# A change to a kernel

A Trainium2 kernel in Tile for eight cores. Each change is traced through the code before it is run; then its result is given, and at the end why.

## The inputs

From the reference program:

~~~python
D_MODEL = 1024
BATCH = 1
SEQ = 1024
DEPTH = 1
DEC_BATCH = 1
DEC_SEQ = 4096
PAST_LEN = 128
HEAD_DIM = 64
N_HEADS = 8
KV_HEADS = 2
GROUP = N_HEADS // KV_HEADS
D_ATTN = N_HEADS * HEAD_DIM
D_KV = KV_HEADS * HEAD_DIM
D_CONV = D_MODEL // 2
CONV_GROUPS = 8
D_MIX = D_ATTN + D_CONV
WINDOW = 128
BLOCK = 128
KEY_SPAN = BLOCK + 2 * WINDOW
CONV_K = 31
CONV_PAD = (CONV_K - 1) // 2
PROJ_WIDTH = D_ATTN + 2 * D_KV + D_ATTN + 2 * D_CONV + D_CONV
SPLITS = (D_ATTN, D_ATTN + D_KV, D_ATTN + 2 * D_KV, 2 * D_ATTN + 2 * D_KV,
          2 * D_ATTN + 2 * D_KV + 2 * D_CONV)
EPS = 1e-6
NEG = -1e30
kernel_name = "hymba_swa_conformer_encoder"
_drawn_inputs = setup_float32
def setup_float32(seed: int = 0) -> dict:
    key = jax.random.key(0)
    ks = jax.random.split(key, 12)
    f32 = jnp.float32
    x_prompt = jax.random.normal(ks[0], (BATCH, SEQ, D_MODEL), f32)
    x_sample = jax.random.normal(ks[1], (DEC_BATCH, DEC_SEQ, D_MODEL), f32)
    norm_g = 1.0 + 0.02 * jax.random.normal(ks[2], (DEPTH, D_MODEL), f32)
    w_in = jax.random.normal(ks[3], (DEPTH, D_MODEL, PROJ_WIDTH), f32) * D_MODEL ** -0.5
    attn_sink = 0.5 * jax.random.normal(ks[4], (DEPTH, N_HEADS), f32)
    dw_w = jax.random.normal(ks[5], (DEPTH, CONV_K, D_CONV), f32) * CONV_K ** -0.5
    dw_b = 0.02 * jax.random.normal(ks[6], (DEPTH, D_CONV), f32)
    conv_ln_g = 1.0 + 0.02 * jax.random.normal(ks[7], (DEPTH, D_CONV), f32)
    conv_ln_b = 0.02 * jax.random.normal(ks[8], (DEPTH, D_CONV), f32)
    w_out = jax.random.normal(ks[9], (DEPTH, D_MIX, D_MODEL), f32) * D_MIX ** -0.5
    final_g = 1.0 + 0.02 * jax.random.normal(ks[10], (D_MODEL,), f32)
    return {"x_prompt": x_prompt, "x_sample": x_sample, "norm_g": norm_g, "w_in": w_in,
            "attn_sink": attn_sink, "dw_w": dw_w, "dw_b": dw_b, "conv_ln_g": conv_ln_g,
            "conv_ln_b": conv_ln_b, "w_out": w_out, "final_g": final_g}
def setup_float32(seed=0):
    import zlib
    import numpy as np
    out = dict(_drawn_inputs(seed))
    spreads = {}
    factors = {'norm_g': 6.787,
     'attn_sink': 8.0,
     'dw_b': 18.662,
     'conv_ln_g': 34.932,
     'conv_ln_b': 35.617,
     'final_g': 8.497}
    for name, (base, spread) in spreads.items():
        noise = np.random.default_rng([zlib.crc32(name.encode()), seed]).standard_normal(out[name].shape)
        drawn = base * np.exp(spread * noise) if base else spread * noise
        out[name] = __import__('jax').numpy.asarray(drawn.astype(out[name].dtype))
    for name, factor in factors.items():
        out[name] = (out[name] * factor).astype(out[name].dtype)
    return out
def setup_inputs():
    return {k: jnp.asarray(v).astype(jnp.bfloat16) for k, v in setup_float32(0).items()}
~~~

## The kernel

This version passes the check below.

~~~python
import numpy as np
from concourse import bass, mybir
from concourse.libnrt import PhysicalAddress
from concourse.replica_groups import get_dma_mask_from_physical, logical_to_physical_core_id
BF = mybir.dt.bfloat16
F32 = mybir.dt.float32
ACT = mybir.ActivationFunctionType
ALU = mybir.AluOpType
D = 1024
NB = 5
T = NB * 128
EPS = 1e-6
SEG = (0, 544)
PADT = 704
GROUPS = [list(range(8))]
def input_shard_spec():
    ax = ("core_a", "core_b", "hbm")
    return {"x_prompt": (None, ax, None), "x_sample": (None, ax, None)}
def _tables():
    q = np.arange(128)[:, None]
    j = np.arange(384)[None, :]
    dist = np.abs(q - j + 128)
    far = np.where(dist <= 128, dist, 1e33).astype(np.float32)
    stack = (np.arange(128)[:, None] % 32 == np.arange(32)[None, :]).astype(np.float32)
    ident = np.eye(128, dtype=np.float32)
    edge = np.zeros((8, 2), np.float32)
    edge[0, 0] = 1e33
    edge[7, 1] = 1e33
    return ident, far, stack, edge
def kernel(tc, ins, outs):
    nc = tc.nc
    V, G, A, PE, SP = nc.vector, nc.gpsimd, nc.scalar, nc.tensor, nc.sync
    ident_np, far_np, stack_np, edge_np = _tables()
    ident_d = nc.inline_tensor(ident_np, "k_ident")
    far_d = nc.inline_tensor(far_np, "k_far")
    stack_d = nc.inline_tensor(stack_np, "k_stack")
    edge_d = nc.inline_tensor(edge_np, "k_edge")
    w_in = ins["w_in"][0]
    w_out_d = ins["w_out"][0]
    pid = nc.partition_id()
    from contextlib import ExitStack
    from itertools import chain, repeat
    with ExitStack() as top:
        a = top.enter_context(tc.sbuf_pool(name="a", bufs=1))
        ov = top.enter_context(tc.sbuf_pool(name="ov", bufs=1))
        wk = top.enter_context(tc.sbuf_pool(name="wk", bufs=2))
        psum = top.enter_context(tc.psum_pool(name="ps", bufs=2))
        top.enter_context(tc.manual_schedule(engines={nc.gpsimd.engine}))
        x = a.tile([128, NB, D], BF, name="x")
        mixT = a.tile([128, 8, T], BF, name="mixT")
        w_out = a.tile([128, 8, D], BF, name="w_out")
        fg = a.tile([128, D], BF, name="fg")
        ident = a.tile([128, 128], BF, name="ident")
        mhalf = a.tile([128, 8], F32, name="mhalf")
        gate = a.tile([128, 8, T], BF, name="gate")
        qT = a.tile([128, 4, T], BF, name="qT")
        kv = a.tile([128, 2, 9, 128], BF, name="kv")
        def over(shape, dt, name, offset):
            return ov.tile(shape, dt, name=name, offset=offset)
        h2 = over([128, 4, PADT], BF, "h2", 97792)
        hT = over([128, 8, T], BF, "hT", 75264)
        identf = over([128, 128], F32, "identf", 74752)
        kvr = over([128, 10, 768], BF, "kvr", 54272)
        her = over([128, 10, 256], BF, "her", 16384)
        V.memset(mixT[:, 0, 0:512], 0.0)
        dw = over([32, 512], BF, "dw", 72704)
        V.memset(dw[:], 0.0)
        A.dma_start(out=identf[:], in_=ident_d[:, :])
        ng = a.tile([128, 8], BF, name="ng")
        G.dma_start(out=ng[:], in_=ins["norm_g"][0].rearrange("(k p) -> p k", p=128))
        for tb in range(4):
            SP.dma_start(out=x[:, tb, :], in_=ins["x_sample"][0, tb * 128:(tb + 1) * 128, :])
        SP.dma_start(out=x[:, 4, :], in_=ins["x_prompt"][0])
        w = {}
        offs = {"kv": (512, 256, 16384), "u": (1280, 1024, 0), "ga": (768, 512, 37888), "q": (0, 512, 21504),
                "gc": (2304, 512, 46080)}
        for name, (c0, n, off) in offs.items():
            w[name] = over([128, 8, n], BF, "w_" + name, off)
        pieces = [("u", 512, 512, 2), ("u", 0, 512, 2), ("ga", 0, 512, 4),
                  ("gc", 0, 512, 8)]
        SP.dma_start(out=w["kv"][:], in_=w_in[:, 512:768].rearrange("(k p) n -> p k n", p=128))
        for k in (0, 4):
            SP.dma_start(out=w["q"][:, k:k + 4, :], in_=w_in[k * 128:(k + 4) * 128, 0:512].rearrange("(k p) n -> p k n", p=128))
        far = over([128, 384], F32, "far", 69632)
        SP.dma_start(out=far[:], in_=far_d[:, :])
        SP.dma_start(out=dw[0:31, :], in_=ins["dw_w"][0])
        prm = a.tile([128, 3, 4], BF, name="prm")
        for i, nm in enumerate(("dw_b", "conv_ln_g", "conv_ln_b")):
            SP.dma_start(out=prm[:, i, :], in_=ins[nm][0].rearrange("(b p) -> p b", p=128))
        sinkb = a.tile([128, 8], BF, name="sinkb")
        SP.dma_start(out=sinkb[:], in_=ins["attn_sink"][0:1, :].broadcast_to([128, 8]))
        stackf = a.tile([128, 32], F32, name="stackf")
        SP.dma_start(out=stackf[:], in_=stack_d[:, :])
        for name, h, m, kk in pieces:
            c0 = offs[name][0]
            for k in range(0, 8, kk):
                SP.dma_start(out=w[name][:, k:k + kk, h:h + m],
                             in_=w_in[k * 128:(k + kk) * 128, c0 + h:c0 + h + m].rearrange("(k p) n -> p k n", p=128))
        SP.dma_start(out=w_out[:], in_=w_out_d.rearrange("(k p) n -> p k n", p=128))
        V.memset(mhalf[:], -0.5)
        for s in (0, 9):
            V.memset(kvr[:, s, :], 0.0)
        V.memset(h2[:, :, 542:544], 0.0)
        V.memset(h2[:, :, 702:704], 0.0)
        he = a.tile([128, 4, 4, 16], BF, name="he")
        V.memset(he[:], 0.0)
        onesm = a.tile([128, 128], BF, name="onesm")
        V.memset(onesm[:], 1.0 / 512)
        ones1 = a.tile([128, 128], BF, name="ones1")
        V.memset(ones1[:], 1.0)
        V.tensor_copy(ident[:], identf[:])
        ident4 = a.tile([128, 128], BF, name="ident4")
        V.tensor_scalar(ident4[:], identf[:], 4.0, None, ALU.mult)
        ngf = a.tile([128, 8], F32, name="ngf")
        V.tensor_copy(ngf[:], ng[:])
        ss = a.tile([128, NB], F32, name="ss")
        rr = a.tile([128, NB], F32, name="rr")
        kp = psum.tile([128, 512], F32, name="kp", tag="s", bufs=3)
        vp = psum.tile([128, 512], F32, name="vp", tag="s", bufs=3)
        kvp = psum.tile([128, 2, 128], F32, name="kvp", tag="s", bufs=3)
        xn, tp = {}, {}
        def square(tb):
            junk = wk.tile([128, D], BF, name="junk", tag="t1")
            A.activation(junk[:], x[:, tb, :], ACT.Square, scale=1.0 / 32, accum_out=ss[:, tb:tb + 1])
            G.tensor_scalar(ss[:, tb:tb + 1], ss[:, tb:tb + 1], EPS, 0.0, ALU.add, ALU.add)
            G.tensor_tensor(rr[:, tb:tb + 1], ss[:, tb:tb + 1], mhalf[:, 0:1], ALU.pow)
        def normed(tb):
            xn[tb] = wk.tile([128, D], BF, name="xn", tag="t2")
            V.tensor_scalar(xn[tb][:], x[:, tb, :], rr[:, tb:tb + 1], None, ALU.mult)
            tp[tb] = psum.tile([128, 8, 128], BF, name="tp", tag="t")
            for k in range(8):
                PE.transpose(tp[tb][:, k, :], xn[tb][:, k * 128:(k + 1) * 128], ident[:])
        def moved(tb):
            tok = slice(tb * 128, (tb + 1) * 128)
            n = 8 if tb < 2 else 5
            V.tensor_tensor(hT[:, 0:n, tok], tp[tb][:, 0:n, :], ngf[:, 0:n].unsqueeze(2).broadcast_to([128, n, 128]),
                            ALU.mult)
            for k in range(n, 8):
                A.mul(hT[:, k, tok], tp[tb][:, k, :], ngf[:, k:k + 1])
        def keys(tb):
            tok = slice(tb * 128, (tb + 1) * 128)
            ko = kp[:, tok] if tb < 4 else kvp[:, 0, :]
            vo = vp[:, tok] if tb < 4 else kvp[:, 1, :]
            for k in range(8):
                PE.matmul(ko, w["kv"][:, k, 0:128], hT[:, k, tok], start=k == 0, stop=k == 7)
            for k in range(8):
                PE.matmul(vo, hT[:, k, tok], w["kv"][:, k, 128:256], start=k == 0, stop=k == 7)
        dve_order = ExitStack()
        dve_order.enter_context(tc.manual_schedule(engines={nc.vector.engine}))
        with tc.manual_schedule(engines={nc.tensor.engine}):
            for tb in range(NB):
                square(tb)
            warm = psum.tile([128, 512], F32, name="warm", tag="p", bufs=1)
            for _ in range(9):
                PE.matmul(warm[:], mixT[:, 0, 0:128], mixT[:, 0, 0:512], start=True, stop=True)
            normed(0)
            PE.matmul(warm[:], mixT[:, 0, 0:128], mixT[:, 0, 0:512], start=True, stop=True)
            normed(1)
            for _ in range(2):
                PE.matmul(warm[:], mixT[:, 0, 0:128], mixT[:, 0, 0:512], start=True, stop=True)
            for tb in range(NB):
                moved(tb)
                if tb + 2 < NB:
                    normed(tb + 2)
                keys(tb)
        wq2 = over([128, 8, 4, 2, 64], BF, "wq2", 29696)
        for g in range(2):
            V.tensor_copy(wq2[:, :, :, g, :], w["q"][:, :, g * 256:(g + 1) * 256].rearrange("p k (i n) -> p k i n", i=4))
        A.copy(kv[:, 0, 1:5, :].rearrange("p b t -> p (b t)"), kp[:])
        A.copy(kv[:, 1, 1:5, :].rearrange("p b t -> p (b t)"), vp[:])
        A.copy(kv[:, :, 7, :], kvp[:])
        kve = a.tile([128, 2, 3, 128], BF, name="kve")
        for e, s in enumerate((7, 4, 1)):
            V.tensor_copy(kve[:, :, e, :], kv[:, :, s, :])
        edge = a.tile([128, 2], F32, name="edge")
        G.dma_start(out=edge[:], in_=edge_d[bass.ds(pid, 1), :].broadcast_to([128, 2]))
        G.dma_start(out=fg[:], in_=ins["final_g"][None, :].broadcast_to([128, D]))
        bias = [over([128, 8, 384], BF, "bias0", 85504), over([128, 8, 384], BF, "bias1", 91648),
                over([128, 8, 384], BF, "bias2", 103424), over([128, 8, 384], BF, "bias3", 109568)]
        def build_bias(v):
            fv = far
            if v:
                fv = over([128, 384], F32, "farv%d" % v, 71168)
                G.tensor_copy(fv[:], far[:])
                if v & 1:
                    G.tensor_scalar(fv[:, 0:128], far[:, 0:128], edge[:, 0:1], 0.0, ALU.add, ALU.add)
                if v & 2:
                    G.tensor_scalar(fv[:, 256:384], far[:, 256:384], edge[:, 1:2], 0.0, ALU.add, ALU.add)
            for h in range(8):
                G.tensor_scalar(bias[v][:, h, :], fv[:], -(2.0 ** -(h + 1)), 0.0, ALU.mult, ALU.add)
        build_bias(0)
        with tc.collective(replica_groups=GROUPS, shared_outs=[kvr[:]], sems=1) as cc:
            inc = cc.remote_dma_broadcast_einops(kvr[:, 1:9, :], kve[:].rearrange("p a b c -> p (a b c)"),
                                                 remote_sem=cc.sems[0], repeat="R p f -> S p R f")
            cc.wait_inc(cc.sems[0], inc, acquire=[kvr[:]])
        prmf = a.tile([128, 3, 4], F32, name="prmf")
        hprm = a.tile([128, 3, 4], F32, name="hprm")
        sink = a.tile([128, 8], F32, name="sink")
        nsink = a.tile([128, 8], F32, name="nsink")
        stack = a.tile([128, 32], BF, name="stack")
        wst = a.tile([128, 16, 8], BF, name="wst")
        wc = a.tile([128, 128, 32], BF, name="wc")
        def params():
            V.tensor_copy(prmf[:], prm[:])
            V.tensor_scalar(hprm[:], prm[:], 0.5, None, ALU.mult)
            V.tensor_copy(sink[:], sinkb[:])
            V.tensor_scalar(nsink[:], sinkb[:], -1.0, None, ALU.mult)
            V.tensor_copy(stack[:], stackf[:])
            dwT = over([32, 16, 32], BF, "dwT", 73728)
            V.transpose(dwT[:].rearrange("p a b -> p (a b)"), dw[:])
            for j in range(4):
                V.tensor_scalar(wst[32 * j:32 * j + 32, :, :], dwT[:, :, j::4], 0.5, None, ALU.mult)
        def build_wc():
            G.tensor_tensor(wc[:], stack[:].unsqueeze(1).broadcast_to([128, 128, 32]),
                            wst[:].rearrange("p a k -> p (a k)").unsqueeze(2).broadcast_to([128, 128, 32]), ALU.mult)
        def banks(tags):
            while True:
                yield from tags
        def proj(wt, c0, big, small, late=False):
            for k in range(8):
                lhsT = wt[:, k, c0:c0 + 128]
                PE.matmul(big, lhsT, hT[:, k, 0:512], start=k == 0, stop=k == 7)
                if not late:
                    PE.matmul(small, lhsT, hT[:, k, 512:640], start=k == 0, stop=k == 7)
                yield
            if late:
                for k in range(8):
                    PE.matmul(small, wt[:, k, c0:c0 + 128], hT[:, k, 512:640], start=k == 0, stop=k == 7)
                yield
        BUFS = {"m": 2, "p": 1, "s": 3, "t": 2}
        def bank(tag):
            return psum.tile([128, 512], F32, name="bk_" + tag, tag=tag, bufs=BUFS[tag])
        def gates(nm, tags):
            o = 0 if nm == "ga" else 4
            for i in range(4):
                pb = bank(next(tags))
                for k in range(8):
                    PE.matmul(pb[:], w[nm][:, k, i * 128:(i + 1) * 128], hT[:, k, 0:512], start=k == 0, stop=k == 7)
                    yield
                tg = wk.tile([128, 512], BF, name="tg")
                A.activation(tg[:], pb[:], ACT.Tanh, scale=0.5)
                V.scalar_tensor_tensor(gate[:, o + i, 0:512], tg[:], 1.0, pb[:], ALU.add, ALU.mult)
            pp = bank("p")
            for i in range(4):
                for k in range(8):
                    PE.matmul(pp[:, i * 128:(i + 1) * 128], w[nm][:, k, i * 128:(i + 1) * 128], hT[:, k, 512:640],
                              start=k == 0, stop=k == 7)
                    if k % 4 == 3:
                        yield
            tg = wk.tile([128, 512], BF, name="tg")
            A.activation(tg[:], pp[:], ACT.Tanh, scale=0.5)
            V.scalar_tensor_tensor(gate[:, o:o + 4, 512:640], tg[:].rearrange("p (i t) -> p i t", i=4), 1.0,
                                   pp[:].rearrange("p (i t) -> p i t", i=4), ALU.add, ALU.mult)
        def drain(gen):
            for _ in gen:
                pass
        params()
        dve_order.close()
        def queries():
            qp = bank("p")
            for i in range(4):
                qb = bank("m")
                yield from proj(wq2[:].rearrange("p k i g n -> p k (i g n)"), i * 128, qb[:], qp[:, i * 128:(i + 1) * 128])
                A.mul(qT[:, i, 0:512], qb[:], 0.125)
            A.mul(qT[:, :, 512:640], qp[:].rearrange("p (i t) -> p i t", i=4), 0.125)
        done, ungated = set(), []
        bias_of = (bias[1], bias[0], bias[0], bias[2], bias[3])
        def attention(tb, fill):
            bt = bias_of[tb]
            fill = iter(fill) if isinstance(fill, tuple) else repeat(fill)
            s0 = tb if tb < 4 else 6
            tok = slice(tb * 128, (tb + 1) * 128)
            nm_ = wk.tile([128, 8], F32, name="nm_")
            sm = wk.tile([128, 8], F32, name="sm")
            av = wk.tile([128, 8, 64], F32, name="av", bufs=1)
            def scores(i):
                ps = []
                for g in range(2):
                    sp_ = psum.tile([128, 384], F32, name="sp_", tag="s", bufs=3)
                    PE.matmul(sp_[:], qT[64 * g:64 * g + 64, i, tok],
                              kv[64 * g:64 * g + 64, 0, s0:s0 + 3, :].rearrange("p a t -> p (a t)"),
                              start=True, stop=True)
                    ps.append(sp_)
                out = []
                for g in range(2):
                    h = 4 * g + i
                    V.tensor_tensor_reduce(ps[g][:], ps[g][:], bt[:, h, :], -1.0, nsink[:, h:h + 1],
                                           ALU.add, ALU.min, nm_[:, h:h + 1])
                    p = wk.tile([128, 384], BF, name="p", bufs=4)
                    A.activation(p[:], ps[g][:], ACT.Exp, bias=nm_[:, h:h + 1], scale=-1.0, accum_out=sm[:, h:h + 1])
                    out.append(p)
                return out
            nxt = scores(0)
            yield next(fill)
            for i in range(4):
                cur = nxt
                if i < 3:
                    nxt = scores(i + 1)
                yield next(fill)
                ptv = psum.tile([128, 512], F32, name="ptv", tag="t", bufs=2)
                pt = ptv[:].bitcast(BF)
                for g in range(2):
                    for kb in range(3):
                        c = (g * 3 + kb) * 128
                        PE.transpose(pt[:, c:c + 128], cur[g][:, kb * 128:(kb + 1) * 128], ident[:])
                pts = wk.tile([128, 2, 3, 128], BF, name="pts")
                (V.tensor_copy if i % 2 else A.copy)(pts[:].rearrange("p g k t -> p (g k t)"), pt[:, 0:768])
                yield next(fill)
                if i == 3:
                    es = wk.tile([128, 8], F32, name="es")
                    V.tensor_tensor(es[:], nm_[:], sink[:], ALU.add)
                    A.activation(es[:], es[:], ACT.Exp)
                    den = wk.tile([128, 8], F32, name="den")
                    V.tensor_tensor(den[:], es[:], sm[:], ALU.add)
                    V.tensor_scalar(den[:], den[:], 0.5, None, ALU.mult)
                    rd = wk.tile([128, 8], F32, name="rd")
                    V.reciprocal(rd[:], den[:])
                for g in range(2):
                    for kb in range(3):
                        PE.matmul(ptv[:, 384 + 64 * g:448 + 64 * g], pts[:, g, kb, :],
                                  kv[:, 1, s0 + kb, 64 * g:64 * g + 64], start=kb == 0, stop=kb == 2)
                A.copy(av[:, i::4, :], ptv[:, 384:512].rearrange("p (g d) -> p g d", g=2))
            ao = wk.tile([128, 8, 64], BF, name="ao")
            V.tensor_tensor(ao[:], av[:], rd[:].unsqueeze(2).broadcast_to([128, 8, 64]), ALU.mult)
            yield 2 * next(fill)
            aoT = psum.tile([128, 4, 128], BF, name="aoT", tag="t", bufs=2)
            for i in range(4):
                PE.transpose(aoT[:, i, :], ao[:].rearrange("p h d -> p (h d)")[:, i * 128:(i + 1) * 128], ident[:])
            if "ga" in done:
                V.tensor_tensor(mixT[:, 0:4, tok], aoT[:], gate[:, 0:4, tok], ALU.mult)
            else:
                V.tensor_copy(mixT[:, 0:4, tok], aoT[:])
                ungated.append(tok)
        hc = over([128, 4, T], BF, "hc", 97792)
        def conv_mm(pb, b, k, c):
            for q in range(4):
                PE.matmul(pb(slice(32 * q, 32 * q + 32)), wc[:, (4 * b + q) * 8 + k, :], st[:, b, q, c[0] + 4 * k:c[1] + 4 * k],
                          start=k == 0, stop=k == 7, tile_position=(0, 32 * q))
        def conv_a():
            for b in range(4):
                pb = bank("m")
                for k in range(8):
                    conv_mm(lambda r: pb[r, 0:384], b, k, (0, 384))
                    yield
                A.activation(hc[:, b, 0:384], pb[:, 0:384], ACT.Identity, bias=prmf[:, 0, b:b + 1])
        def conv_b():
            for b in range(4):
                pb = bank("m")
                for o, c in ((0, 384), (128, 544)):
                    for k in range(8):
                        conv_mm(lambda r: pb[r, o:o + 128], b, k, (c, c + 128))
                        if k % 2:
                            yield
                A.activation(hc[:, b, 384:640], pb[:, 0:256], ACT.Identity, bias=prmf[:, 0, b:b + 1])
        rbs = a.tile([128, T], BF, name="rbs")
        def conv_norm(c0, c1, waits):
            n = c1 - c0
            for _ in range(waits[0]):
                yield
            pn = bank("p")
            for b in range(4):
                PE.matmul(pn[:, 0:n], onesm[:], hc[:, b, c0:c1], start=b == 0, stop=b == 3)
            sq = over([128, 4, n], BF, "sq%d" % c0, 94208 if c0 else 37888)
            for b in range(4):
                V.tensor_tensor(hc[:, b, c0:c1], hc[:, b, c0:c1], pn[:, 0:n], ALU.subtract)
                (A.activation(sq[:, b, :], hc[:, b, c0:c1], ACT.Square) if b % 2 == 0 else
                 G.tensor_tensor(sq[:, b, :], hc[:, b, c0:c1], hc[:, b, c0:c1], ALU.mult))
            for _ in range(waits[1]):
                yield
            nb = n // 128
            for t in range(nb):
                for b in range(4):
                    PE.matmul(pn[:, n + t:n + t + 1], sq[:, b, t * 128:(t + 1) * 128], onesm[:, 0:1],
                              start=b == 0, stop=b == 3)
            ve = wk.tile([128, 8], F32, name="ve")
            V.tensor_scalar(ve[:, 0:nb], pn[:, n:n + nb], EPS, None, ALU.add)
            rs = wk.tile([128, 8], F32, name="rs")
            G.tensor_tensor(rs[:, 0:nb], ve[:, 0:nb], mhalf[:, 0:nb], ALU.pow)
            dg = wk.tile([128, 3, 128], BF, name="dg")
            for t in range(nb):
                V.tensor_scalar(dg[:, t, :], ident[:], rs[:, t:t + 1], None, ALU.mult)
            for _ in range(waits[2]):
                yield
            PE.matmul(pn[:, 0:n], ones1[:], dg[:, 0:nb, :].rearrange("p a t -> p (a t)"), start=True, stop=True)
            A.copy(rbs[:, c0:c1], pn[:, 0:n])
        def conv_out(t0, n):
            z0 = wk.tile([128, 4, n], BF, name="z0", tag="t1")
            tz = wk.tile([128, 4, n], BF, name="tz", tag="t2")
            V.tensor_tensor(z0[:], hc[:, :, t0:t0 + n], rbs[:, t0:t0 + n].unsqueeze(1).broadcast_to([128, 4, n]), ALU.mult)
            for b in range(4):
                A.activation(tz[:, b, :], z0[:, b, :], ACT.Tanh, scale=hprm[:, 1, b:b + 1], bias=hprm[:, 2, b:b + 1])
                V.tensor_scalar(z0[:, b, :], z0[:, b, :], prmf[:, 1, b:b + 1], prmf[:, 2, b:b + 1], ALU.mult, ALU.add)
            for b in (0, 2):
                (G if b else V).tensor_tensor(z0[:, b:b + 2, :], z0[:, b:b + 2, :], gate[:, 4 + b:6 + b, t0:t0 + n], ALU.mult)
                V.scalar_tensor_tensor(mixT[:, 4 + b:6 + b, t0:t0 + n], tz[:, b:b + 2, :], 1.0, z0[:, b:b + 2, :],
                                       ALU.add, ALU.mult)
        ev = {tb: (22528 + 14336 * n, "e%d" % tb) for n, tb in enumerate((1, 2, 0, 3, 4))}
        cnt = [0]
        P2P = (1, 2, 0, 4, 3)
        NEAR, FAR = (0, 64, 128), (0, 32, 64, 128)
        def along(g, h):
            for _ in g:
                next(h, None)
                yield 1
            drain(h)
        last = ExitStack()
        slots = {}
        def open_last():
            for tb in P2P:
                slots[tb] = over([128, 7, D], BF, ev[tb][1], ev[tb][0])
            slots["cc"] = last.enter_context(tc.collective(replica_groups=GROUPS,
                                                           shared_outs=[slots[tb][:] for tb in P2P], sems=5 * (len(NEAR) + len(FAR) - 2)))
        def send(tb, o):
            every, cc = slots[tb], slots["cc"]
            for arm in tc.SwitchCoreId([mybir.EngineType.Pool], n=128):
                rank = arm.logical % 8
                root = arm.logical - rank
                dst = [logical_to_physical_core_id(root + r, arm.node_id_4) for r in range(8)]
                to = PhysicalAddress.from_phys(dst[0], node_id=arm.node_id_4)
                masks = [get_dma_mask_from_physical(d, dst[0]) for d in dst]
                if rank == 0:
                    cc.wait_entry_barrier(synchronizes=[every[:]])
                for sem, rows, ranks in parts(tb):
                    if rank in ranks:
                        cc.remote_dma(every[rows, rank - 1, :], o[rows, :], remote_sem=cc.sems[sem], pid=to.pnc,
                                      routing_id=to.rid, dma_engine_mask=masks[rank])
                    if rank == 0:
                        cc.wait_inc(cc.sems[sem], sum(masks[r].bit_count() for r in ranks),
                                    acquire=[every[rows, ranks[0] - 1:ranks[-1], :]])
            return every
        def parts(tb):
            at = P2P.index(tb)
            cuts = [(r, a, b) for r, c in ((range(1, 4), NEAR), (range(4, 8), FAR)) for a, b in zip(c, c[1:])]
            return [(len(cuts) * at + n, slice(a, b), r) for n, (r, a, b) in enumerate(cuts)]
        def output(tb, tg=("m", "m"), step=1):
            n_ = cnt[0]
            cnt[0] += 1
            o = over([128, D], BF, "o%d" % tb, 109568 + 2048 * n_ if n_ < 3 else 103424 + 2048 * (n_ - 3))
            s2 = wk.tile([128, 4], F32, name="s2")
            ps = [bank(t) for t in tg]
            for n in range(2):
                PE.matmul(ps[n][:], ident4[:], x[:, tb, n * 512:(n + 1) * 512], start=True, stop=False)
                yield
            for k0 in (0, 4):
                for n in range(2):
                    for k in range(k0, k0 + 4):
                        PE.matmul(ps[n][:], mixT[:, k, tb * 128:(tb + 1) * 128], w_out[:, k, n * 512:(n + 1) * 512],
                                  start=False, stop=k == 7)
                        if k % step == step - 1:
                            yield
            for n in range(2):
                junk = wk.tile([128, 512], BF, name="junk2")
                A.activation(junk[:], ps[n][:], ACT.Square, scale=1.0 / 32, accum_out=s2[:, n:n + 1])
            G.tensor_scalar(s2[:, 2:3], s2[:, 0:1], s2[:, 1:2], 16 * EPS, ALU.add, ALU.add)
            G.tensor_tensor(s2[:, 3:4], s2[:, 2:3], mhalf[:, 0:1], ALU.pow)
            V.scalar_tensor_tensor(o[:, 0:512], ps[0][:], s2[:, 3:4], fg[:, 0:512], ALU.mult, ALU.mult)
            A.activation(o[:, 512:1024], ps[1][:], ACT.Copy, scale=s2[:, 3:4])
            V.tensor_tensor(o[:, 512:1024], o[:, 512:1024], fg[:, 512:1024], ALU.mult)
            if tb < 4:
                dst = outs[1][0].rearrange("(r b p) f -> b p r f", r=8, b=4)[tb]
            else:
                dst = outs[0][0].rearrange("(r p) f -> p r f", r=8)
            G.dma_start(out=dst[:, 0, :], in_=o[:], cond=pid == 0)
            every = send(tb, o)
            for _, rows, ranks in parts(tb):
                SP.dma_start(out=dst[rows, ranks[0]:ranks[-1] + 1, :], in_=every[rows, ranks[0] - 1:ranks[-1], :],
                             cond=pid == 0)
        def mix(main, filler):
            for n in main:
                for _ in range(n):
                    next(filler, None)
        def seq(*gens):
            for g in gens:
                for _ in g:
                    yield 1
        for s in (0, 9):
            V.memset(her[:, s, :], 0.0)
        def conv_in():
            for b in range(4):
                if b % 2 == 0:
                    pp = bank("p")
                    pv = pp[:].rearrange("p (b e t) -> p b e t", b=2, e=2)
                gb, vb = bank("m"), bank("m")
                yield from proj(w["u"], 512 + b * 128, gb[:], pv[:, b % 2, 0, :], b % 2 == 0)
                tg = wk.tile([128, 512], BF, name="tg")
                A.activation(tg[:], gb[:], ACT.Tanh, scale=0.5)
                yield from proj(w["u"], b * 128, vb[:], pv[:, b % 2, 1, :])
                V.scalar_tensor_tensor(h2[:, b, 15:527], tg[:], 1.0, vb[:], ALU.add, ALU.mult)
                if b % 2:
                    tg = wk.tile([128, 512], BF, name="tg")
                    tp_ = tg[:, 0:256].rearrange("p (b t) -> p b t", b=2)
                    A.activation(tp_, pv[:, :, 0, :], ACT.Tanh, scale=0.5)
                    V.scalar_tensor_tensor(h2[:, b - 1:b + 1, 559:687], tp_, 1.0, pv[:, :, 1, :], ALU.add, ALU.mult)
            for e, o in enumerate((559, 15, 687 - 15, 527 - 15)):
                V.tensor_copy(he[:, :, e, 0:15], h2[:, :, o:o + 15])
        top.enter_context(tc.manual_schedule(engines={nc.tensor.engine}))
        coll = ExitStack()
        cc = coll.enter_context(tc.collective(replica_groups=GROUPS, shared_outs=[her[:]], sems=1))
        build_bias(1)
        kvr6 = kvr[:].rearrange("p s (a e t) -> p s a e t", a=2, e=3)
        G.tensor_copy(kv[:, :, 0, :], kvr6[:, bass.ds(pid, 1), :, 1, :].squeeze(1))
        G.tensor_copy(kv[:, :, 6, :], kvr6[:, bass.ds(pid, 1), :, 0, :].squeeze(1))
        G.tensor_copy(kv[:, :, 5, :], kvr6[:, bass.ds(pid + 2, 1), :, 2, :].squeeze(1))
        G.tensor_copy(kv[:, :, 8, :], kvr6[:, bass.ds(pid + 2, 1), :, 0, :].squeeze(1))
        build_bias(3)
        build_bias(2)
        build_wc()
        st = over([128, 4, 4, PADT], BF, "st", 0)
        def exchange():
            inc = cc.remote_dma_broadcast_einops(her[:, 1:9, :], he[:].rearrange("p a b c -> p (a b c)"),
                                                 remote_sem=cc.sems[0], repeat="R p f -> S p R f")
            cc.wait_inc(cc.sems[0], inc, acquire=[her[:]])
            coll.close()
            her6 = her[:].rearrange("p s (b e t) -> p s b e t", b=4, e=4)
            G.tensor_copy(h2[:, :, 544:559], her6[:, bass.ds(pid, 1), :, 2, 0:15].squeeze(1))
            G.tensor_copy(h2[:, :, 0:15], her6[:, bass.ds(pid, 1), :, 3, 0:15].squeeze(1))
            G.tensor_copy(h2[:, :, 687:702], her6[:, bass.ds(pid + 2, 1), :, 0, 0:15].squeeze(1))
            G.tensor_copy(h2[:, :, 527:542], her6[:, bass.ds(pid + 2, 1), :, 1, 0:15].squeeze(1))
            for q in range(4):
                for j in range(4):
                    (SP if j % 2 else G).dma_start(out=st[32 * j:32 * j + 32, :, q, 0:PADT - 3],
                                                   in_=h2[32 * q:32 * q + 32, :, j:j + PADT - 3])
        def stream():
            yield from queries()
            yield from conv_in()
            exchange()
            yield from gates("ga", banks(("m",)))
            done.add("ga")
            for tok in ungated:
                G.tensor_tensor(mixT[:, 0:4, tok], mixT[:, 0:4, tok], gate[:, 0:4, tok], ALU.mult)
            yield from conv_a()
            yield from along(conv_b(), conv_norm(0, 384, (5, 14, 10)))
            yield from along(gates("gc", banks(("m",))), conv_norm(384, 640, (3, 11, 8)))
            conv_out(128, 256)
            open_last()
            yield from output(1, step=4)
            conv_out(0, 128)
            yield from output(2, ("p", "s"))
            conv_out(384, 256)
            yield from output(0)
            yield from output(4, ("s", "s"))
        f = stream()
        for _ in range(9):
            next(f)
        mix(chain(attention(1, (9, 6, 5, 5, 5, 4, 4, 3, 3, 3)), *(attention(tb, n) for tb, n in ((2, 5), (0, 5), (4, 7), (3, 5)))), f)
        drain(f)
        drain(output(3, ("t", "t")))
        last.close()
~~~

## The check

Each version is built for the chip and then run in the instruction-level simulator with its race detector on. The run must end, and the outputs must be finite and agree with the reference within bounds. A version can fail by a data race, a semaphore race, a deadlock, NaN or inf, wrong values, a read of memory that it has not written, or a refusal by the build. The simulator fills memory that was never written with NaN and refuses most reads of bytes that still belong to an earlier tile. Tile gives a tile its slot at its first write; tiles of one tag take their slots in the order in which the code first writes them, while other ready work may be reordered; a deadlock over slots is found when the kernel is built.

## Change 1, to the kernel above

~~~diff
--- before.py
+++ after.py
@@ -231,6 +231,9 @@
         def bank(tag):
             return psum.tile([128, 512], F32, name="bk_" + tag, tag=tag, bufs=BUFS[tag])
         def gates(nm, tags):
+            yield from gates_sample(nm, tags)
+            yield from gates_prompt(nm, "p")
+        def gates_sample(nm, tags):
             o = 0 if nm == "ga" else 4
             for i in range(4):
                 pb = bank(next(tags))
@@ -240,7 +243,9 @@
                 tg = wk.tile([128, 512], BF, name="tg")
                 A.activation(tg[:], pb[:], ACT.Tanh, scale=0.5)
                 V.scalar_tensor_tensor(gate[:, o + i, 0:512], tg[:], 1.0, pb[:], ALU.add, ALU.mult)
-            pp = bank("p")
+        def gates_prompt(nm, tag):
+            o = 0 if nm == "ga" else 4
+            pp = bank(tag)
             for i in range(4):
                 for k in range(8):
                     PE.matmul(pp[:, i * 128:(i + 1) * 128], w[nm][:, k, i * 128:(i + 1) * 128], hT[:, k, 512:640],
@@ -431,7 +436,8 @@
         def parts(tb):
             at = P2P.index(tb)
             cuts = [(r, a, b) for r, c in ((range(1, 4), NEAR), (range(4, 8), FAR)) for a, b in zip(c, c[1:])]
-            return [(len(cuts) * at + n, slice(a, b), r) for n, (r, a, b) in enumerate(cuts)]
+            order = (0, 2, 1, 3, 4) if at < 2 else range(5)
+            return [(len(cuts) * at + n, slice(a, b), r) for n, (r, a, b) in ((n, cuts[n]) for n in order)]
         def output(tb, tg=("m", "m"), step=1):
             n_ = cnt[0]
             cnt[0] += 1
@@ -530,14 +536,15 @@
                 G.tensor_tensor(mixT[:, 0:4, tok], mixT[:, 0:4, tok], gate[:, 0:4, tok], ALU.mult)
             yield from conv_a()
             yield from along(conv_b(), conv_norm(0, 384, (5, 14, 10)))
-            yield from along(gates("gc", banks(("m",))), conv_norm(384, 640, (3, 11, 8)))
+            yield from along(gates_sample("gc", banks(("m",))), conv_norm(384, 640, (3, 11, 8)))
             conv_out(128, 256)
             open_last()
             yield from output(1, step=4)
             conv_out(0, 128)
             yield from output(2, ("p", "s"))
+            yield from output(0)
+            yield from gates_prompt("gc", "p")
             conv_out(384, 256)
-            yield from output(0)
             yield from output(4, ("s", "s"))
         f = stream()
         for _ in range(9):
~~~

### Trace

1. The diff, hunk by hunk.
- `gates` becomes a wrapper over `gates_sample(nm, tags)` (tag "m" banks, `gate[:, o+i, 0:512]`) and `gates_prompt(nm, "p")` (tag "p" bank, `gate[:, o:o+4, 512:640]`).
- `gates_prompt` defines its own `o` and takes `bank(tag)`.
- `parts` returns its entries in order 0, 2, 1, 3, 4 for the first two blocks of `P2P`.
- `stream` keeps only `gates_sample("gc")` beside `conv_norm(384, 640)`. `output(0)` moves ahead of `conv_out(384, 256)`, and `gates_prompt("gc", "p")` goes between them, after `open_last()`.

2. Does the split lose anything for "ga"? `yield from gates("ga", ...)` still runs both halves, giving 32 + 8 = 40 yields, with the same `o`, shapes and bank. It is identical.

3. Does the new order in `parts` mismatch semaphores? The cuts are (1..3, 0:64), (1..3, 64:128), (4..7, 0:32), (4..7, 32:64), (4..7, 64:128). The index `len(cuts) * at + n` still comes from n itself, so block 1 uses 0, 2, 1, 3, 4 and block 2 uses 5, 7, 6, 8, 9. Sender and rank 0 call the same function, and there are 5 * (3 + 4 - 2) = 25 semaphores. The SP copies read the same rows and ranks. Only the order of waits changes, so this closes.

4. Does `conv_norm(384, 640)` still finish? Its waits are 3 + 11 + 8 = 22, against 32 yields of `gates_sample`, and `along` drains the rest. Its `pn` in tag "p" ends with `A.copy(rbs...)`. That closes.

5. Who writes the prompt gates before they are read? `conv_out(384, 256)` reads `gate[:, 4:8, 384:640]`. Columns 384:512 come from `gates_sample` and 512:640 from `gates_prompt`, which is now directly before it. `output(0)` reads `mixT` columns 0:128, written by `conv_out(0, 128)`. `output(4)` and `output(3)` come after `conv_out(384, 256)`. The data order holds.

6. Do the yields shift an overlay of a bias? Yields before `conv_out(128, 256)`: 32 + 66 + 40 + 32 + 32 + 32 = 234, formerly 242. Consumed: 9 at first, 59 after attention(1), then 114, 169, 246 and 301.
- The last read of `bias3` (scores(3) of attention(4)) is issued at 204. `o1`, at 109568 over it, is written at call 241.
- The last read of `bias2` is issued at 271. Output yields end at 240, 258, 276, then 284 for the gates and 302 for `output(4)`, so `o4` at 103424 comes later.
Both close.

7. Tag "s" in `output(2)`: its bank is now taken at call 242, before scores(0) of attention(3), and is held until its evacuation is emitted at call 259. The three banks leave two for each scores pair. Previously it was also held across scores(1) and scores(2), so two free banks sufficed there too. Tag "p" for `gates_prompt` needs the bank that `output(2)` used. That bank is free only after the `V.scalar_tensor_tensor` on `ps[0]`, which needs `s2[:, 3:4]` from `output(2)`'s two G instructions.

8. Which bytes does the moved `gates_prompt("gc")` read? `w["gc"]` is at 46080 to 54272 (8 * 512 * 2 = 8192 bytes) and `hT` at 75264 to 85504 (10240 bytes). The slots opened by `open_last` are 7 * 1024 * 2 = 14336 bytes each: e1 22528 to 36864, e2 to 51200, e0 to 65536, e3 to 79872, e4 to 94208. So `w["gc"]` lies under e2 and e0, and `hT` under e3 and e4. Before the change all reads of both were ahead of `open_last()`. Now the last reads come after three outputs.

9. When must those slots be free? `open_last` enters one collective with `shared_outs=[slots[tb][:] for tb in P2P]`, all five slots, and peers write into them remotely. One entry barrier covers that collective. `send` on rank 0 calls `cc.wait_entry_barrier(synchronizes=[every[:]])`, and senders may write only once the receiver has declared its buffers ready. If readiness covers the whole list, it needs the earlier tiles there released, `w["gc"]` and `hT` included. A release follows the last accessor, here the matmuls of `gates_prompt`.

10. Can those matmuls be reached while Pool is inside `send(1)`? The tensor queue is under `manual_schedule`, so `gates_prompt` follows the matmuls of `output(2)` and `output(0)`.
- `output(0)` reads `mixT[:, k, 0:128]` for k = 4..7. For k = 6, 7 this depends on the `G.tensor_tensor` for b = 2 in `conv_out(0, 128)`.
- That G instruction is on Pool, also manually ordered, behind `send(1)` of `output(1)`.
- The "p" bank of step 7 likewise needs `output(2)`'s G instructions, which are behind `send(1)`.
So: barrier in `send(1)`, release of `hT` and `w["gc"]`, `gates_prompt`, `output(0)` matmuls, `conv_out(0, 128)` on Pool, `send(1)`. This is a closed cycle, with a second arm through bank "p". The Trainium skill's page on debugging hangs lists an unsatisfiable set of dependencies as a usual cause of a kernel hang.

11. Would readiness slot by slot open the cycle? Then `send(1)` needs only e1, at 22528 to 36864, clear of `w["gc"]` and `hT`. `send(2)` needs e2, but the G instructions that `output(0)` and bank "p" need all precede `send(2)` on Pool, so the matmuls could run and free it. No cycle would remain. The lines that define readiness are not printed. What is printed is one collective, one list and one barrier.

12. Weighing. The copy order, semaphores, bias overlays and banks hold. The riskiest access is the late read of `w["gc"]` and `hT` beneath slots already handed to a collective. With one readiness for all five slots, Pool waits on a release that needs Pool to advance, on every schedule, and the build would find it as a deadlock over slots. A pass remains possible only if each slot is readied separately. The forecast is a deadlock.

Verdict before the run: it deadlocks (chance of passing: 27 in 100).

### Result

The version deadlocked.

~~~text
concourse.bass_interp.DeadlockException: Deadlock detected!
Tile e2_1835 (needed by I-1839, InstRemoteDMABroadcastHostgenTriggerAnt from kernel.py::416) is waiting for a slot of tag 'offset=36864 bytes=14336 bufs=1 align_bytes=32' of pool 'ov' (bufs=1); live tiles on the bytes of that tag's free slots: w_gc_144.
Tile e0_1836 (needed by I-1839, InstRemoteDMABroadcastHostgenTriggerAnt from kernel.py::416) is waiting for a slot of tag 'offset=51200 bytes=14336 bufs=1 align_bytes=32' of pool 'ov' (bufs=1); live tiles on the bytes of that tag's free slots: w_gc_144.
Tile e4_1837 (needed by I-1839, InstRemoteDMABroadcastHostgenTriggerAnt from kernel.py::416) is waiting for a slot of tag 'offset=79872 bytes=14336 bufs=1 align_bytes=32' of pool 'ov' (bufs=1); live tiles on the bytes of that tag's free slots: hT_125.
Tile e3_1838 (needed by I-1839, InstRemoteDMABroadcastHostgenTriggerAnt from kernel.py::416) is waiting for a slot of tag 'offset=65536 bytes=14336 bufs=1 align_bytes=32' of pool 'ov' (bufs=1); live tiles on the bytes of that tag's free slots: hT_125.
Tile bk_m_2740 (needed by I-2742, InstMatmult from kernel.py::448) is waiting for a slot of tag 'm' of pool 'ps' (bufs=2); all of that tag's slots are held by bk_m_1843, bk_m_1844.
If the tiles on a line above must be live at the same time, raise bufs= for their tag or give some of them another tag.
If tiles on the same bytes must be live at the same time, give one of them other bytes, for example with offset= or a larger ring window.
Core 0, ins I-1840, InstRegisterAlu from kernel.py::416 deadlocked waiting for instruction I-1839, InstRemoteDMABroadcastHostgenTriggerAnt from kernel.py::416 to start in instruction I-1840
Core 0, ins I-1867, InstTensorScalarPtr from kernel.py::460 deadlocked waiting for instruction I-1840, InstRegisterAlu from kernel.py::416 to start in instruction I-1867
[cut]
~~~

## Trying a fix

Steps 8 to 10 found this. `w_gc_144` blocks e2 and e0, `hT_125` blocks e4 and e3; I-1839 already waits at `open_last`'s collective, before `send(1)`. The late `gates_prompt("gc", "p")` set it off. Its reads must precede `open_last()`; `conv_out(384, 256)` can stay late.

~~~diff
--- before.py
+++ after.py
@@ -539,4 +539,5 @@
             yield from along(gates_sample("gc", banks(("m",))), conv_norm(384, 640, (3, 11, 8)))
             conv_out(128, 256)
+            yield from gates_prompt("gc", "p")
             open_last()
             yield from output(1, step=4)
@@ -544,5 +545,4 @@
             yield from output(2, ("p", "s"))
             yield from output(0)
-            yield from gates_prompt("gc", "p")
             conv_out(384, 256)
             yield from output(4, ("s", "s"))
~~~

All matmuls on `w["gc"]` and `hT` now precede `open_last()` and need nothing from Pool behind it, so all five slots can free. Bank "p" waits only for `conv_norm(384, 640)`. The eight yields return `output(1)` to call 243, its place in the passing kernel, so the "s" banks and bias overlays fall as there. The remaining risks are the order in `parts` and `conv_out(384, 256)` after `send(0)`; neither forms a cycle, so a pass is likely. Chance of passing: 90 in 100.

The patched version passed the check.

The run confirms that closing all reads of `w["gc"]` and `hT` ahead of `open_last()` removes the deadlock; the patched version was not run on a chip. The patch cures the fault and gives up the prompt gates' place behind three outputs, while `output(0)` stays ahead of `conv_out(384, 256)`. "Its reads must precede `open_last()`" is too strong: slots or operands on other bytes would also break the cycle. The order in `parts` was not tested alone.

## Why change 1 failed

The deciding rule comes from the message: the trigger issued on entering the collective waits for every slot in `shared_outs`, whichever block is sent first. In the failing version the tensor queue could not reach `gates_prompt`, because the "m" banks of `output(1)` are freed only through G instructions behind that trigger. In the kernel before change 1 every read of `w["gc"]` and `hT` came before `open_last()`.

On a chip. The build stops while the instructions are being ordered, so no program exists and nothing reaches a chip.

The trace in hindsight. Steps 8 to 10 decided it.

Step 10 is false in "barrier in `send(1)`": the stalled trigger comes from entering the collective in `open_last()`, so Pool already stops ahead of `output(1)`'s own G instructions. The reported tensor-side block is the "m" bank of `output(0)`'s first matmul, which the trace never names; the `mixT` and "p" arms lie behind it.

Steps 9 and 11 rested on unprinted readiness rules. The result settles that doubt: one trigger names four slots at once.

Step 3 is false in "Only the order of waits changes": `cc.wait_inc` only announces a coming count and executes nothing, and the SP copies, which loop over `parts(tb)`, are reordered too. Each copy still waits for the count of the rows it reads, so that step's conclusion stands, and the patched version passed with that order kept.

To carry over. When a read or write is moved past the entry of a collective, compare its operands' bytes with every slot in `shared_outs`, and follow whether that access can issue while the entry trigger holds Pool.
